# RWKV output normalisation in the late phase: a new order of the interleaved items, and the reciprocal of the group-norm root taken in place

A Trainium2 kernel in raw Bass, reviewed for correctness before it was run.

## The reference

~~~python
import jax, jax.numpy as jnp
from jax import lax
import numpy as np
D_MODEL = 1024
BATCH = 1
SEQ = 512
DEPTH = 1
N_META = 16
HEAD_DIM = 64
SB_HEADS = D_MODEL // (2 * HEAD_DIM)
RW_HEADS = D_MODEL // (2 * HEAD_DIM)
SB_WIDTH = SB_HEADS * HEAD_DIM
RW_WIDTH = RW_HEADS * HEAD_DIM
DECAY_LORA = 64
AAA_LORA = 64
GATE_LORA = 128
RW_SHIFT_WIDTH = 3 * RW_WIDTH + DECAY_LORA + AAA_LORA + GATE_LORA
P_IN = 3 * SB_WIDTH + RW_SHIFT_WIDTH + 2 * D_MODEL
D_FF = -(-8 * D_MODEL // (3 * 256)) * 256
Q_BLOCK = 128
RMS_EPS = 1e-6
GN_EPS = 64e-5
kernel_name = 'hybrid_stickbreak_rwkv7_block'
def rms_norm(x, g):
    xf = x.astype(jnp.float32)
    y = xf * lax.rsqrt(jnp.mean(xf * xf, axis=-1, keepdims=True) + RMS_EPS)
    return (y * g.astype(jnp.float32)).astype(x.dtype)
def token_shift(p, mu):
    prev = jnp.pad(p, ((0, 0), (1, 0), (0, 0)))[:, :-1]
    return p + mu * (prev - p)
def sb_block(q_blk, q_pos, k, v):
    T = k.shape[2]
    z = jnp.einsum('bhqd,bhsd->bhqs', q_blk, k).astype(jnp.float32) * (HEAD_DIM ** -0.5)
    visible = jnp.arange(T)[None, :] < q_pos[:, None]
    neg_log_1m_beta = jnp.where(visible, jax.nn.softplus(z), 0.0)
    between = lax.cumsum(neg_log_1m_beta, axis=3, reverse=True) - neg_log_1m_beta
    weights = jnp.where(visible, jnp.exp(jax.nn.log_sigmoid(z) - between), 0.0)
    return jnp.einsum('bhqs,bhsd->bhqd', weights.astype(v.dtype), v)
def stick_breaking_attention(q, k, v):
    B, T, _ = q.shape
    S = T - N_META
    nb = S // Q_BLOCK
    to_heads = lambda t: t.reshape(B, T, SB_HEADS, HEAD_DIM).transpose(0, 2, 1, 3)
    q, k, v = to_heads(q), to_heads(k), to_heads(v)
    lead = sb_block(q[:, :, :N_META], jnp.arange(N_META), k, v)
    qb = q[:, :, N_META:].reshape(B, SB_HEADS, nb, Q_BLOCK, HEAD_DIM).transpose(2, 0, 1, 3, 4)
    starts = N_META + Q_BLOCK * jnp.arange(nb)
    body = lambda args: sb_block(args[0], args[1] + jnp.arange(Q_BLOCK), k, v)
    out = lax.map(body, (qb, starts))
    out = out.transpose(1, 2, 0, 3, 4).reshape(B, SB_HEADS, S, HEAD_DIM)
    o = jnp.concatenate([lead, out], axis=2)
    return o.transpose(0, 2, 1, 3).reshape(B, T, SB_WIDTH)
def rwkv7_scan(r, decay, k, v, kk, a):
    B, T, H, N = r.shape
    def step(S, inp):
        r_t, w_t, k_t, v_t, kk_t, a_t = inp
        sa = jnp.einsum('bhvk,bhk->bhv', S, -kk_t)
        S = (S * w_t[:, :, None, :] + sa[..., None] * (kk_t * a_t)[:, :, None, :]
             + v_t[..., None] * k_t[:, :, None, :])
        y = jnp.einsum('bhvk,bhk->bhv', S, r_t)
        return S, y
    xs = tuple(jnp.moveaxis(t, 1, 0) for t in (r, decay, k, v, kk, a))
    S0 = jnp.zeros((B, H, N, N), jnp.float32)
    _, ys = lax.scan(step, S0, xs)
    return jnp.moveaxis(ys, 0, 1)
def rwkv7_time_mix(r, k, v, xw, xa, xg, decay_up, decay_base, aaa_up, aaa_base, gate_up,
                   k_k, k_a, r_k, ln_gain, ln_bias):
    B, T, _ = r.shape
    f32 = jnp.float32
    heads = lambda t: t.astype(f32).reshape(B, T, RW_HEADS, HEAD_DIM)
    w_log = -jax.nn.softplus(-(decay_base + jnp.tanh(xw) @ decay_up)) - 0.5
    decay = jnp.exp(-jnp.exp(w_log.astype(f32)))
    a = jax.nn.sigmoid(aaa_base + xa @ aaa_up)
    g = jax.nn.sigmoid(xg) @ gate_up
    kk = heads(k * k_k)
    kk = kk / jnp.maximum(jnp.sqrt(jnp.sum(kk * kk, axis=-1, keepdims=True)), 1e-12)
    k = k * (1.0 + (a - 1.0) * k_a)
    rh, kh, vh, ah = heads(r), heads(k), heads(v), heads(a)
    y = rwkv7_scan(rh, heads(decay), kh, vh, kk, ah)
    mu = jnp.mean(y, axis=-1, keepdims=True)
    var = jnp.mean(jnp.square(y - mu), axis=-1, keepdims=True)
    y = ((y - mu) * lax.rsqrt(var + GN_EPS)).reshape(B, T, RW_WIDTH)
    y = y * ln_gain.astype(f32) + ln_bias.astype(f32)
    bonus = jnp.sum(rh * kh * r_k.astype(f32), axis=-1, keepdims=True) * vh
    y = (y + bonus.reshape(B, T, RW_WIDTH)) * g.astype(f32)
    return y.astype(r.dtype)
def setup_inputs(seed: int = 0) -> dict:
    key = jax.random.key(seed)
    ks = jax.random.split(key, 26)
    nrm = lambda k, shape, s: jax.random.normal(k, shape, jnp.float32) * s
    L = DEPTH
    return {
        'x': nrm(ks[0], (BATCH, SEQ, D_MODEL), 1.0),
        'meta_tokens': nrm(ks[1], (N_META, D_MODEL), 1.0),
        'norm_mix_pre': 1.0 + nrm(ks[2], (L, D_MODEL), 0.05),
        'norm_mix_post': 1.0 + nrm(ks[3], (L, D_MODEL), 0.05),
        'w_in': nrm(ks[4], (L, D_MODEL, P_IN), D_MODEL ** -0.5),
        'rw_shift_mu': jax.random.uniform(ks[5], (L, RW_SHIFT_WIDTH), jnp.float32),
        'rw_decay_up': nrm(ks[6], (L, DECAY_LORA, RW_WIDTH), 0.5 * DECAY_LORA ** -0.5),
        'rw_decay_base': jax.random.uniform(ks[7], (L, RW_WIDTH), jnp.float32, -6.0, -1.0),
        'rw_aaa_up': nrm(ks[8], (L, AAA_LORA, RW_WIDTH), AAA_LORA ** -0.5),
        'rw_aaa_base': nrm(ks[9], (L, RW_WIDTH), 0.1),
        'rw_gate_up': nrm(ks[10], (L, GATE_LORA, RW_WIDTH), GATE_LORA ** -0.5),
        'rw_k_k': 0.85 + nrm(ks[11], (L, RW_WIDTH), 0.1),
        'rw_k_a': 1.0 + nrm(ks[12], (L, RW_WIDTH), 0.1),
        'rw_r_k': nrm(ks[13], (L, RW_HEADS, HEAD_DIM), 0.1),
        'rw_ln_gain': 1.0 + nrm(ks[14], (L, RW_WIDTH), 0.05),
        'rw_ln_bias': nrm(ks[15], (L, RW_WIDTH), 0.02),
        'w_branch_sb': nrm(ks[16], (L, SB_WIDTH, D_MODEL), SB_WIDTH ** -0.5),
        'w_branch_rw': nrm(ks[17], (L, RW_WIDTH, D_MODEL), RW_WIDTH ** -0.5),
        'w_out': nrm(ks[18], (L, D_MODEL, D_MODEL), D_MODEL ** -0.5),
        'norm_ffn_pre': 1.0 + nrm(ks[19], (L, D_MODEL), 0.05),
        'norm_ffn_post': 1.0 + nrm(ks[20], (L, D_MODEL), 0.05),
        'w_ffn_gate': nrm(ks[21], (L, D_MODEL, D_FF), D_MODEL ** -0.5),
        'w_ffn_up': nrm(ks[22], (L, D_MODEL, D_FF), D_MODEL ** -0.5),
        'w_ffn_down': nrm(ks[23], (L, D_FF, D_MODEL), D_FF ** -0.5),
    }
def reference(x, meta_tokens, norm_mix_pre, norm_mix_post, w_in, rw_shift_mu, rw_decay_up,
              rw_decay_base, rw_aaa_up, rw_aaa_base, rw_gate_up, rw_k_k, rw_k_a, rw_r_k,
              rw_ln_gain, rw_ln_bias, w_branch_sb, w_branch_rw, w_out, norm_ffn_pre,
              norm_ffn_post, w_ffn_gate, w_ffn_up, w_ffn_down):
    B = x.shape[0]
    meta = jnp.broadcast_to(meta_tokens[None].astype(x.dtype), (B, N_META, D_MODEL))
    h = jnp.concatenate([meta, x], axis=1)
    cut = [3 * SB_WIDTH, 3 * SB_WIDTH + RW_SHIFT_WIDTH, 3 * SB_WIDTH + RW_SHIFT_WIDTH + D_MODEL]
    rw_cut = [RW_WIDTH, 2 * RW_WIDTH, 3 * RW_WIDTH, 3 * RW_WIDTH + DECAY_LORA,
              3 * RW_WIDTH + DECAY_LORA + AAA_LORA]
    for l in range(DEPTH):
        u = rms_norm(h, norm_mix_pre[l]) @ w_in[l]
        u_sb, u_rw, gate_sb, gate_rw = jnp.split(u, cut, axis=-1)
        sq, sk, sv = jnp.split(u_sb, 3, axis=-1)
        o_sb = stick_breaking_attention(sq, sk, sv)
        u_rw = token_shift(u_rw, rw_shift_mu[l])
        rr, rk, rv, rxw, rxa, rxg = jnp.split(u_rw, rw_cut, axis=-1)
        o_rw = rwkv7_time_mix(rr, rk, rv, rxw, rxa, rxg, rw_decay_up[l], rw_decay_base[l],
                              rw_aaa_up[l], rw_aaa_base[l], rw_gate_up[l], rw_k_k[l], rw_k_a[l],
                              rw_r_k[l], rw_ln_gain[l], rw_ln_bias[l])
        merged = (jax.nn.sigmoid(gate_sb) * (o_sb @ w_branch_sb[l])
                  + jax.nn.sigmoid(gate_rw) * (o_rw @ w_branch_rw[l]))
        h = h + rms_norm(merged @ w_out[l], norm_mix_post[l])
        f = rms_norm(h, norm_ffn_pre[l])
        f = (jax.nn.silu(f @ w_ffn_gate[l]) * (f @ w_ffn_up[l])) @ w_ffn_down[l]
        h = h + rms_norm(f, norm_ffn_post[l])
    return h[:, N_META:]
_drawn_inputs = setup_inputs
def setup_inputs(seed=0):
    import zlib
    import numpy as np
    out = dict(_drawn_inputs(seed))
    spreads = {}
    factors = {'rw_decay_up': 5.002, 'rw_aaa_base': 2.815, 'rw_ln_bias': 5.548}
    for name, (base, spread) in spreads.items():
        noise = np.random.default_rng([zlib.crc32(name.encode()), seed]).standard_normal(out[name].shape)
        drawn = base * np.exp(spread * noise) if base else spread * noise
        out[name] = __import__('jax').numpy.asarray(drawn.astype(out[name].dtype))
    for name, factor in factors.items():
        out[name] = (out[name] * factor).astype(out[name].dtype)
    return out
~~~

## The kernel before

This version passed the check below.

Parts that the change does not touch are left out, as marked.

~~~python
from contextlib import ExitStack
import concourse.bass as bass
from concourse import mybir
F32 = mybir.dt.float32
F32R = mybir.dt.float32r
U8 = mybir.dt.uint8
ALU = mybir.AluOpType
ACT = mybir.ActivationFunctionType
P = 128
D = 1024
SEQ = 512
META = 16
T = META + SEQ
HALF = T // 2
KT = D // P
HD = 64
PAIRS = 4
C = 64
PAD = C - META
NC_ = 1 + SEQ // C
TP = NC_ * C
LEVELS = 6
DFF = 2816
FT = DFF // P
QB = SEQ // P
RMS_EPS = 1e-6
GN_EPS = 64e-5
DEC = 0.6065306597126334
BIG_Z = 40.0
N_ZERO = 4
HIDDEN = -1e30
SQ, SK, SV, RR, RK, RV, XWA, XG, GSB, GRW = 0, 4, 8, 12, 16, 20, 24, 25, 26, 34
V_MU, V_DB, V_AB, V_KK, V_KA, V_RK, V_LG, V_LB = 0, 14, 18, 22, 26, 30, 34, 38
NVEC = 42
K_ID, K_TRI, K_CTRI, K_TM, K_BLK, K_LT, K_LE, K_IST, K_CEN, K_RST = 0, 128, 256, 384, 512, 640, 704, 768, 832, 896
NK = K_RST + T
NB = LEVELS * C
RAW = 4
SPL = 2
BLOCKS = (4, 0, 1, 2, 3)
ORDER = [("xwa", XWA, 0), ("xg", XG, 0)]
for _p in range(PAIRS):
    ORDER += [("r", RR + _p, _p), ("k", RK + _p, _p), ("v", RV + _p, _p), ("sk", SK + _p, _p)]
ORDER += [("sv", SV + _p, _p) for _p in range(PAIRS)] + [("sq", SQ + _p, _p) for _p in range(PAIRS)]
N_IN = len(ORDER)
AHEAD = 3
MERGE = [(kind, _j) for _js in (range(AHEAD, KT), range(AHEAD)) for _j in _js for kind in ("gate_sb", "gate_rw")]
MERGE += [("branch", _j) for _j in range(KT)]
EARLY = 2 * (KT - AHEAD)
PIECES = 2
U_MIX = N_IN
U_OUT = U_MIX + 3 * KT
U_FFN = U_OUT + KT
U_DOWN = U_FFN + 2 * FT
N_UNITS = U_DOWN + FT
N_FFN_LOOP = 2 * FT // RAW
assert U_FFN % SPL == 0 and 2 * FT % RAW == 0 and RAW % SPL == 0
PREP_PE = ["decay", "aaa", "norm"]
PREP_ACT = ["sig", "ksq", "aaa", "inc", "inv", "exc", "rnorm"]
PREP_DVE = ["csum", "max", "recip", "kkn", "a", "bneg", "b", "k_a", "kmod", "rk"]
PREP_POOL = ["csum_x", "kk", "chunk", "r", "k"]
BATCHES = [tuple(range(c, min(c + 2, NC_))) for c in range(0, NC_, 2)]
POST_ITEMS = {"lb": ([], [], [], ["lb0", "lb1", "lb2", "lb3"]),
              "gates": (["gate0", "gate1"], [], [], []),
              "square": ([], ["sq0", "sq1"], [], []),
              "var": (["var0", "var1"], ["root0", "root1"], [], []),
              "recip0": ([], [], ["recip0"], []), "recip1": ([], [], ["recip1"], []),
              "norm": ([], [], ["norm0", "norm1", "add0", "add1"], []),
              "out": ([], ["hi0", "hi1"], ["out0", "out1"], ["lo0", "lo1"])}
LATE = [("osb", 0), ("lb", 0), ("gates", 0), ("gates", 1), ("square", 0), ("unit", 0), ("var", 0), ("unit", 1),
        ("recip0", 0), ("square", 1), ("var", 1), ("unit", 2), ("recip1", 0), ("unit", 3), ("norm", 0), ("recip0", 1),
        ("out", 0), ("unit", 4), ("recip1", 1), ("norm", 1), ("unit", 5), ("out", 1)]
LATE += [("unit", i) for i in range(2 * AHEAD, len(MERGE) - EARLY)]
POST_PE, POST_ACT, POST_DVE, POST_POOL = (
    [("post", r, step) for item, r in LATE if item in POST_ITEMS for step in POST_ITEMS[item][e]] for e in range(4))
OUT_ORDER = (0, 1, 2, 3)
FIRST = 3 * P
WO_FIRST = 2
OUT_BANKS = (6, 0, 2, 4)
DOWN_ORDER = (2, 3, 0, 1)
HELD = 6
U_HELD = N_UNITS - HELD
def tail_steps(lists):
    return [f"{s}{t - i}" for t in range(QB + len(lists) - 1) for i, steps in enumerate(lists)
            if 0 <= t - i < QB for s in steps]
TAIL_1_ACT = ["sq_a0", "sq_b0", "root0", "sq_a1", "sq_b1", "root1", "sq_f0", "root_f0", "sq_f1", "root_f1",
              "sq_a2", "sq_b2", "root2", "sq_f2", "root_f2", "sq_a3", "sq_b3", "root3", "sq_f3", "root_f3"]
TAIL_1 = ["z_b0", "mean0", "z_a0", "z_b1", "mean1", "z_a1", "rec0", "res0", "z_f0", "rec1", "res1", "z_f1",
          "rec_f0", "xn0", "rec_f1", "xn1", "z_b2", "mean2", "z_a2", "rec2", "res2", "z_f2", "rec_f2", "xn2",
          "z_b3", "mean3", "z_a3", "rec3", "res3", "z_f3", "rec_f3", "xn3"]
TAIL_FFN = ["silu", "act", "hi", "lo"]
TAIL_2_ACT = tail_steps([["sq_a", "sq_b", "root"]])
TAIL_2 = tail_steps([["gain_a", "mean_a", "gain_b", "rec", "res_a", "res_b"]])
FFN_AT = len(TAIL_1)
LAST_AT = FFN_AT + FT * len(TAIL_FFN)
def after(steps, n, step):
    return n * len(steps) + steps.index(step) + 1
LAST_C = NC_ - 1
KINDS = {"i": "inv", "s": "seq", "a": "att", "h": "sum", "m": "meta", "g": "gate", "u": "unit"}
def order(text):
    return [(KINDS[t[0]], int(t[1:t.index(".")]), t[t.index(".") + 1:]) for t in text.split()]
def signals(steps):
    return [t for t in steps if t[0] not in ("gate", "unit") or t[2] == "raw"]
ORDER_PE = order("""
i0.A m0.Q i0.L s0.F a0.Q2 s0.RB i0.W1 i0.R0 a0.Q1 g0.G0 i0.Y1 a0.Q0 i0.W2 i0.R1 s0.T1 m1.Q h0.C3 i0.Y2 h0.C2
s0.T0 i0.W3 i0.R2 s0.T2 g0.G1 i0.Y3 a1.Q2 h0.C1 i0.W4 i0.R3 h0.C0 a1.Q1 i0.Y4 h0.C4 i0.W5 i0.R4 a1.Q0 s0.Z i0.Y5
h1.C3 g1.G0 i1.A i1.L h1.C2 s0.SA g1.G1 i1.W1 i1.R0 h1.C1 s0.OUT s0.S i1.Y1 h1.C0 g2.G0 i1.W2 i1.R1 h1.C4 s1.F
i1.Y2 s1.RB g2.G1 i1.W3 s1.T0 s1.T1 s1.T2 i1.R2 h2.C3 a0.O i1.Y3 s1.Z1 s1.Z h2.C2 i1.W4 i1.R3 s1.SA h2.C1 a2.Q2
i1.Y4 s1.OUT1 s1.OUT s1.S i1.W5 i1.R4 h2.C0 a2.Q1 i1.Y5 s2.F s2.RB h2.C4 i2.A i2.L s2.T0 s2.T1 s2.T2 h3.C3 a2.Q0
i2.W1 i2.R0 s2.Z1 s2.Z h3.C2 g3.G0 i2.Y1 s2.SA h3.C1 i2.W2 i2.R1 s2.OUT1 s2.OUT s2.S i2.Y2 h3.C0 g3.G1 h3.C4
s3.F s3.RB i2.W3 i2.R2 h4.C3 g4.G0 h4.C2 i2.Y3 s3.T1 s3.T0 s3.T2 a1.O i2.W4 i2.R3 s3.Z1 s3.Z h4.C1 g4.G1 s3.SA
h4.C0 s3.OUT1 i2.Y4 s3.OUT s3.S i2.W5 i2.R4 h4.C4 a3.Q2 s4.F s4.RB i2.Y5 a3.Q1 s4.T1 s4.T0 s4.T2 i3.A i3.L h5.C3
g5.G0 s4.Z1 s4.Z i3.W1 i3.R0 s4.SA h5.C2 g5.G1 i3.Y1 s4.OUT1 s4.OUT s4.S i3.W2 i3.R1 a3.Q0 s5.F s5.RB i3.Y2
h5.C1 g6.G0 s5.T1 s5.T0 i3.W3 i3.R2 s5.T2 h5.C0 g6.G1 s5.Z1 s5.Z i3.Y3 h5.C4 s5.SA i3.W4 i3.R3 s5.OUT1 s5.OUT
s5.S i3.Y4 g7.G0 s6.F s6.RB i3.W5 i3.R4 h6.C3 g7.G1 s6.T1 s6.T0 s6.T2 i3.Y5 h6.C2 g8.G0 s6.Z1 s6.Z i4.A i4.L
s6.SA h6.C1 s6.OUT1 s6.OUT s6.S i4.W1 i4.R0 h6.C0 s7.F i4.Y1 s7.RB h6.C4 i4.W2 i4.R1 g8.G1 s7.T1 s7.T0 s7.T2
i4.Y2 h7.C3 g9.G0 h7.C2 s7.Z1 s7.Z i4.W3 i4.R2 s7.SA h7.C1 s7.OUT1 i4.Y3 s7.OUT s7.S i4.W4 i4.R3 h7.C0 i4.Y4
s8.F s8.RB h7.C4 i4.W5 i4.R4 s8.T2 a2.O s8.Z1 s8.Z i4.Y5 a3.O s8.SA g9.G1 s8.OUT1 s8.OUT u0.U
""")
ORDER_ACT = order("""
m0.z a0.z2 m0.exp i0.w1 i0.xt0 h0.exp1 a0.z1 h0.ln1 a0.z0 i0.xt1 i0.w2 m0.ln h0.exp0 h0.ln0 i0.xt2 i0.w3 s0.kh
s0.bh m1.z g0.hi h0.w1 a1.z2 i0.xt3 i0.w4 h1.exp1 a1.z1 h1.ln1 i0.xt4 i0.w5 a1.z0 h1.exp0 s0.z h1.ln0 h0.w0
s0.sa h1.w1 g1.hi i1.w1 i1.xt0 h2.exp1 h2.ln1 s0.out h1.w0 i1.xt1 i1.w2 h2.exp0 h2.ln0 a0.wm s1.kh i1.xt2 i1.w3
s1.bh g2.hi a0.o s1.z h2.w1 i1.w4 i1.xt3 s1.sa h3.exp1 a2.z2 h3.ln1 s1.out i1.w5 i1.xt4 a2.z1 h2.w0 h3.exp0
s2.kh s2.bh h3.ln0 i2.xt0 s2.z i2.w1 a2.z0 h3.w1 s2.sa i2.w2 i2.xt1 h4.exp1 s2.out h4.ln1 h3.w0 g3.hi h4.exp0
a1.wm i2.w3 i2.xt2 h4.ln0 m1.exp s3.bh s3.kh m1.ln a1.o h4.w1 s3.z i2.xt3 h5.exp1 h5.ln1 s3.sa i2.w4 g4.hi h4.w0
s3.out i2.xt4 i2.w5 a3.z2 h5.exp0 h5.ln0 s4.kh s4.bh a3.z1 s4.z i3.w1 i3.xt0 s4.sa h5.w1 g5.hi s4.out i3.xt1
i3.w2 a3.z0 h6.exp1 h6.ln1 i3.xt2 s5.bh i3.w3 s5.kh h5.w0 g6.hi s5.z s5.sa i3.xt3 i3.w4 h6.exp0 s5.out h6.ln0
a2.wm i3.w5 i3.xt4 g7.hi s6.kh s6.bh h6.w1 s6.z s6.sa h7.exp1 s6.out i4.xt0 i4.w1 h7.ln1 h6.w0 i4.w2 i4.xt1
h7.exp0 h7.ln0 s7.bh s7.kh g8.hi s7.z i4.w3 s7.sa i4.xt2 h7.w1 s7.out i4.w4 i4.xt3 h7.w0 i4.xt4 i4.w5 a3.wm a2.o
s8.z a3.o s8.sa g9.hi s8.out
""")
ORDER_DVE = order("""
i0.x0 i0.aab m0.min s0.aak s0.arb s0.ark h0.min1 i0.x1 h0.max1 h0.hi1 h0.lo1 h0.min0 m0.max h0.s3 m0.hi i0.x2
h0.s2 m0.lo h0.max0 h0.hi0 h0.lo0 i0.x3 s0.v g0.raw h0.s1 h1.min1 g0.lo h0.s0 i0.x4 h0.s4 h1.min0 h1.max1 h1.hi1
h1.lo1 i0.x5 h1.s3 i1.x0 h1.max0 i1.aab h1.hi0 h1.s2 h1.lo0 s0.decay g1.raw h1.s1 h2.min1 g1.lo i1.x1 h1.s0
h2.max1 h2.hi1 h2.lo1 s0.s h2.min0 h1.s4 i1.x2 s1.ark s1.arb s1.aak h2.max0 g2.raw h2.hi0 h2.s3 h2.lo0 s1.v
g2.lo i1.x3 h2.s2 s1.decay h3.min1 h2.s1 i1.x4 h3.max1 h3.hi1 h3.lo1 s1.s h2.s0 i1.x5 s2.arb s2.aak s2.ark
h3.min0 h2.s4 i2.x0 i2.aab s2.v h3.s3 h3.max0 h3.hi0 h3.lo0 h3.s2 i2.x1 s2.decay h3.s1 h4.min1 i2.x2 s2.s h3.s0
h4.max1 h4.hi1 h4.lo1 g3.raw h4.min0 h3.s4 s3.arb g3.lo h4.s3 s3.aak s3.ark m1.min h4.s2 h4.max0 i2.x3 h4.hi0
s3.v h4.lo0 m1.max m1.hi m1.lo h5.min1 h4.s1 g4.raw h5.max1 s3.decay h4.s0 i2.x4 h5.hi1 h5.lo1 g4.lo s3.s h4.s4
h5.min0 s4.aak s4.arb s4.ark i2.x5 h5.max0 i3.x0 s4.v i3.aab h5.s3 h5.hi0 h5.lo0 s4.decay h5.s2 g5.raw i3.x1
g5.lo s4.s s5.aak s5.arb i3.x2 s5.ark h6.min1 h5.s1 h6.max1 h6.hi1 h6.lo1 h5.s0 s5.v g6.raw i3.x3 g6.lo s5.decay
h6.min0 h5.s4 i3.x4 s5.s h6.max0 s6.ark s6.aak s6.arb h6.s3 h6.hi0 h6.lo0 g7.raw g7.lo i3.x5 s6.v h6.s2 i4.x0
i4.aab s6.decay h6.s1 h7.min1 s6.s h6.s0 i4.x1 s7.arb s7.aak h7.min0 s7.ark h6.s4 h7.max1 h7.hi1 h7.lo1 g8.raw
i4.x2 h7.s3 h7.max0 s7.v h7.hi0 h7.lo0 h7.s2 g8.lo s7.decay h7.s1 i4.x3 s7.s h7.s0 i4.x4 s8.arb s8.ark s8.aak
h7.s4 s8.v i4.x5 g9.raw g9.lo
""")
ORDER_POOL = order("""
i0.ident s0.bh a0.m3 a0.m2 s0.kh a0.m1 a0.m0 a1.m2 a1.m3 a1.m1 i1.ident a1.m0 s1.kh s1.bh a2.m3 a2.m2 i2.ident
a2.m1 s2.bh s2.kh a2.m0 s3.bh s3.kh i3.ident s4.bh s4.kh a3.m3 a3.m2 a3.m1 s5.kh s5.bh a3.m0 s6.bh s6.kh
i4.ident s7.kh s7.bh
""")
MIX_PE, MIX_ACT, MIX_DVE, MIX_POOL = (signals(t) for t in (ORDER_PE, ORDER_ACT, ORDER_DVE, ORDER_POOL))
# ... lines 155 to 158 left out
def build(nc, x, meta, w_in, w_sb, w_rw, w_out, w_g, w_u, w_d, decay_up, aaa_up, gate_up,
          vecs, g_mix_pre, g_mix_post, g_ffn_pre, g_ffn_post, kf, kb, out):
    with ExitStack() as ctx:
        def sem(name):
            return ctx.enter_context(nc.semaphore(name))
# ... lines 164 to 182 left out
        bytes_ = sb("byte_masks", [P, NB], U8)
        vcol = sb("vec_cols", [P, NVEC + 4])
        small = sb("small", [P, 32])
        gup = sb("gate_up_w", [P, 512])
# ... lines 187 to 259 left out
        NS = 1280
# ... lines 261 to 283 left out
        ysq = [sb(f"y_sq{i}", [P, SEQ]) for i in range(2)]
        yrec = [sb(f"y_rec{i}", [P, SEQ]) for i in range(2)]
        yrs = [sb(f"y_rs{i}", [P, SEQ]) for i in range(2)]
        yo = [sb(f"y_o{i}", [P, SEQ]) for i in range(2)]
        yrs += [sb(f"y_rs{i}", [P, SEQ]) for i in range(2, 4)]
        def at(offset, name, shape, dt=F32):
            cursor[0] = offset
# ... lines 291 to 307 left out
        psum = ctx.enter_context(nc.psum_tensor("psum", [P, 8, 512], F32))
# ... lines 309 to 354 left out
        mix_pe, mix_act, mix_dve, mix_pool = (sem(f"mix_{e}") for e in ("pe", "act", "dve", "pool"))
        post_pe, post_act, post_dve, post_pool = (sem(f"post_{e}") for e in ("pe", "act", "dve", "pool"))
        osb_h = sem("osb_h")
        osb_l = sem("osb_l")
# ... lines 359 to 429 left out
        WIDTH = [SEQ - P * j for j in range(QB)]
        OFF = [sum(WIDTH[:j]) for j in range(QB + 1)]
        PART = (slice(0, OFF[2]), slice(OFF[2], NS))
        SPAN = {0: slice(0, OFF[1]), 1: slice(OFF[1], OFF[2]), 2: slice(OFF[2], NS)}
        IB, SB_ = 0, 2
        CBANK, QBANKS, GBANK = 4, (5, 6), 7
        kept = nc.dram_tensor("kept_gates", (EARLY, P, SEQ), F32, kind="Internal").ap()
        kept_bonus = nc.dram_tensor("kept_bonus", (P, PAIRS, SEQ), F32, kind="Internal").ap()
        def cols(c):
            return slice(c * C, (c + 1) * C)
        def head(h):
            return slice(h * C, (h + 1) * C)
        def y_of(p):
            return ar[:, 0, p, C:TP]
        def meta_rows(h):
# ... lines 445 to 507 left out
        def _(pool):
# ... lines 509 to 521 left out
            for p in range(PAIRS):
# ... lines 523 to 527 left out
                pool.wait_ge(shifted, 2 + 3 * p + 2)
                g.tensor_scalar(kkn[:], kp[p % 2][:], vcol[:, V_KK + p:V_KK + p + 1], None,
                                ALU.mult).then_inc(prep_pool, 1)
                pool.wait_ge(prep_act, after(PREP_ACT, p, "inc"))
# ... lines 532 to 570 left out
            g.tensor_sub(osb_lo[:], qT[:], osb_hi[:].bitcast(F32)).then_inc(osb_l, 1)
            for item, r in LATE:
                if item == "lb":
                    pool.wait_ge(bonus_back, 16)
                    for p in range(PAIRS):
                        g.tensor_scalar(bonus[:, p, :], bonus[:, p, :], vcol[:, V_LB + p:V_LB + p + 1], None,
                                        ALU.add).then_inc(post_pool, 1)
                for q in range(2):
                    p = 2 * r + q
                    if item == "out":
                        pool.wait_ge(post_act, upto(POST_ACT, "post", r, f"hi{q}"))
                        g.tensor_sub(orw_lo[:, p, :], yo[q][:], orw_hi[:, p, :].bitcast(F32)).then_inc(post_pool, 1)
        def gate_no(i):
# ... lines 584 to 588 left out
        def _(act):
            s_ = nc.scalar
            def norm_hi(n, width, c0, b=None):
                b = 4 + n % 4 if b is None else b
                for h in range(2):
                    act.wait_ge(n_tp, n + h + 1)
                    s_.activation(h_hi[:, 4 * h:4 * h + 4, c0:c0 + width], quads(b + h, width),
                                  ACT.Copy).then_inc(n_hi, 1)
            def square(i):
                b = BLOCKS[i]
                n = META if b == 4 else P
# ... lines 600 to 607 left out
            s_.activation(small[:, 31:32], small[:, 5:6], ACT.Sqrt).then_inc(n_rs, 1)
            square(0)
            for i in range(len(BLOCKS)):
                if i + 1 < len(BLOCKS):
                    square(i + 1)
                root(i)
                if i == 2:
# ... lines 615 to 620 left out
            act.wait_ge(vec_tp, 1)
            s_.activation(vcol[:, 0:NVEC], psum[:, 7, 0:NVEC], ACT.Copy).then_inc(vec_ok, 1)
            n_shift = 0
            for u, (kind, f, p) in enumerate(ORDER):
# ... lines 625 to 650 left out
                if q in range(PAIRS) and step == 0:
# ... lines 652 to 654 left out
                    s_.activation(halves(sig_w[:]), both(4), ACT.Sigmoid,
                                  bias=vcol[:, V_DB + q:V_DB + q + 1]).then_inc(prep_act, 1)
                    act.wait_ge(shifted, 2 + 3 * q + 2)
                    s_.activation(ksq[:], kp[q % 2][:], ACT.Square,
                                  scale=vcol[:, V_KK + q:V_KK + q + 1]).then_inc(prep_act, 1)
                if q in range(PAIRS) and step == 1:
                    act.wait_ge(prep_pe, after(PREP_PE, q, "aaa"))
                    s_.activation(halves(a_gate[:]), both(6), ACT.Sigmoid,
                                  bias=vcol[:, V_AB + q:V_AB + q + 1]).then_inc(prep_act, 1)
                    if q:
                        act.wait_ge(prep_pool, after(PREP_POOL, q - 1, "k"))
# ... lines 666 to 680 left out
            for kind, n, s in ORDER_ACT:
# ... lines 682 to 735 left out
                if kind == "att":
# ... lines 737 to 746 left out
                    if s == "o":
                        act.wait_ge(mix_pe, upto(MIX_PE, "att", n, "O"))
                        s_.activation(qT[:, n, :], bank(QBANKS[1]), ACT.Copy).then_inc(mix_act, 1)
            for kind, i in LATE:
                if kind == "osb":
                    act.wait_ge(mix_act, len(MIX_ACT))
                    act.wait_ge(mix_pool, len(MIX_POOL))
                    act.wait_ge(mix_pe, len(MIX_PE))
                    act.wait_ge(eps_ok, 2)
                    s_.activation(osb_hi[:], qT[:], ACT.Copy).then_inc(osb_h, 1)
                if kind == "square":
                    for q in range(2):
                        if i:
                            act.wait_ge(post_pe, upto(POST_PE, "post", i - 1, f"var{q}"))
                        s_.activation(ysq[q][:], y_of(2 * i + q), ACT.Square).then_inc(post_act, 1)
                if kind == "var":
                    for q in range(2):
                        act.wait_ge(post_pe, upto(POST_PE, "post", i, f"var{q}"))
                        s_.activation(yrs[2 * i + q][:], bank(6 + q), ACT.Sqrt, bias=small[:, 7:8],
                                      scale=1.0 / HD).then_inc(post_act, 1)
                if kind == "out":
                    for q in range(2):
                        act.wait_ge(post_dve, upto(POST_DVE, "post", i, f"out{q}"))
                        s_.activation(orw_hi[:, 2 * i + q, :], yo[q][:], ACT.Copy).then_inc(post_act, 1)
                if kind == "unit":
                    u = U_MIX + EARLY + i
                    what, j = MERGE[EARLY + i]
# ... lines 774 to 857 left out
        def _(dve):
# ... lines 859 to 865 left out
            def mean(i):
# ... lines 867 to 870 left out
                dve.wait_ge(n_dve, 2 * i + 2)
                v_.reciprocal(small[:, 16 + b:17 + b], small[:, 8 + b:9 + b]).then_inc(n_dve, 1)
            v_.memset(small[:, 6:7], RMS_EPS).then_inc(eps_ok, 1)
            v_.memset(small[:, 7:8], GN_EPS).then_inc(eps_ok, 1)
# ... lines 875 to 890 left out
            dve.wait_ge(vec_ok, 1)
            v_.tensor_scalar(vcol[:, NVEC:NVEC + PAIRS], vcol[:, V_KA:V_KA + PAIRS], -1.0, 1.0,
                             ALU.mult, ALU.add).then_inc(vec_ok, 1)
            dve.wait_ge(vec_ok, 2)
            dve.wait_ge(edge, 9)
            n_shift = 0
            for u, (kind, f, p) in enumerate(ORDER):
                if kind in ("xwa", "xg", "r", "k", "v"):
# ... lines 899 to 908 left out
                    mu = V_MU + f - RR
                    v_.scalar_tensor_tensor(dst, diff[:], vcol[:, mu:mu + 1], st[:, 1:T + 1],
                                            ALU.mult, ALU.add).then_inc(shifted, 1)
                    n_shift += 1
# ... lines 913 to 924 left out
                if q in range(PAIRS) and step == 1:
                    dve.wait_ge(prep_pe, after(PREP_PE, q, "norm"))
                    v_.tensor_scalar(halves(ksq[:]), both(4), 1e-24, None, ALU.max).then_inc(prep_dve, 1)
                    dve.wait_ge(prep_dve, after(PREP_DVE, q, "max"))
                    v_.reciprocal(rnorm[:], ksq[:]).then_inc(prep_dve, 1)
                if q in range(PAIRS) and step == 2:
                    dve.wait_ge(prep_pool, after(PREP_POOL, q, "kk"))
# ... lines 932 to 938 left out
                    if q:
                        dve.wait_ge(prep_pool, after(PREP_POOL, q - 1, "k"))
                        dve.wait_ge(bonus_pe, q)
                    v_.tensor_scalar(kmod[:], a_gate[:], vcol[:, V_KA + q:V_KA + q + 1],
                                     vcol[:, NVEC + q:NVEC + q + 1], ALU.mult, ALU.add).then_inc(prep_dve, 1)
                    dve.wait_ge(prep_dve, after(PREP_DVE, q, "k_a"))
                    v_.tensor_mul(kmod[:], kmod[:], kp[q % 2][:]).then_inc(prep_dve, 1)
                    dve.wait_ge(prep_dve, after(PREP_DVE, q, "kmod"))
                    v_.scalar_tensor_tensor(rkp[:], rp[q % 2][:], vcol[:, V_RK + q:V_RK + q + 1], kmod[:],
                                            ALU.mult, ALU.mult).then_inc(prep_dve, 1)
            dve.wait_ge(mix_zero, N_ZERO)
# ... lines 950 to 975 left out
                    if s == "ark":
                        v_.tensor_tensor(by_side(ark[:]), sides(SB_, 0, 2, P, C, P), sides_of(st_le, 2), ALU.mult).then_inc(mix_dve, 1)
                    if s == "arb":
                        v_.tensor_tensor(by_side(arb[:]), sides(SB_, 256, 2), sides_of(st_le, 2), ALU.mult).then_inc(mix_dve, 1)
                    if s == "v":
                        dve.wait_ge(mix_pe, upto(MIX_PE, "seq", c, "T2"))
                        if c != LAST_C:
                            dve.wait_ge(mix_act, last_of(MIX_ACT, "seq", c, ("bh", "kh")))
                        v_.tensor_copy(by_side(v_tm[:]), sides(SB_, 256, 2)).then_inc(mix_dve, 1)
                    if s == "decay":
                        dve.wait_ge(mix_pe, upto(MIX_PE, "seq", c, "SA"))
                        pcb = pc[:, :, c:c + 1].to_broadcast([P, PAIRS, C])
                        v_.tensor_tensor(z_st[:], s_st[:], pcb, ALU.mult).then_inc(mix_dve, 1)
                    if s == "s":
                        dve.wait_ge(mix_act, upto(MIX_ACT, "seq", c, "out"))
                        dve.wait_ge(mix_dve, upto(MIX_DVE, "seq", c, "decay"))
                        v_.tensor_tensor(by_side(s_st[:]), sides(SB_, 128, 2), by_side(z_st[:]), ALU.add).then_inc(mix_dve, 1)
                if kind == "gate":
                    if s == "raw":
                        if n >= 2:
                            dve.wait_ge(gate_kept[n % 2], 16 * (n // 2))
                        dve.wait_ge(w_used, U_MIX + n + 1)
                        v_.tensor_copy(gate_raw[n % 2][:], bank(GBANK)).then_inc(mix_dve, 1)
                    else:
                        lo_unit(dve, U_MIX + n + 2)
                if kind == "meta":
                    if s == "min":
                        dve.wait_ge(mix_act, upto(MIX_ACT, "meta", n, "z"))
                        if n:
                            dve.wait_ge(mix_pe, upto(MIX_PE, "sum", 4 * n - 1, "C4"))
                        v_.tensor_scalar(spm_[:], zm[n][:], BIG_Z, None, ALU.min).then_inc(mix_dve, 1)
                    if s == "max":
                        dve.wait_ge(mix_act, upto(MIX_ACT, "meta", n, "ln"))
                        v_.tensor_tensor(spm_[:], spm_[:], zm[n][:], ALU.max).then_inc(mix_dve, 1)
                    if s == "hi":
                        dve.wait_ge(mix_dve, upto(MIX_DVE, "meta", n, "max"))
                        v_.tensor_copy(spm_hi[:], spm_[:]).then_inc(mix_dve, 1)
                    if s == "lo":
                        dve.wait_ge(mix_dve, upto(MIX_DVE, "meta", n, "hi"))
                        v_.tensor_sub(spm_lo[:], spm_[:], spm_hi[:].bitcast(F32)).then_inc(mix_dve, 1)
                if kind == "sum":
                    p = h // 2
                    z_h = zs[p % 2][:, h % 2, :]
                    if s == "min1":
                        dve.wait_ge(mix_act, upto(MIX_ACT, "att", p, "z2"))
                        dve.wait_ge(mix_pool, last_of(MIX_POOL, "att", p, ("m2", "m3")))
                        if h:
                            dve.wait_ge(mix_pe, upto(MIX_PE, "sum", h - 1, "C1"))
                        v_.tensor_scalar(sp_[:, PART[1]], z_h[:, PART[1]], BIG_Z, None, ALU.min).then_inc(mix_dve, 1)
                    if s == "min0":
                        dve.wait_ge(mix_act, last_of(MIX_ACT, "att", p, ("z0", "z1")))
                        dve.wait_ge(mix_pool, last_of(MIX_POOL, "att", p, ("m0", "m1")))
                        if h:
                            dve.wait_ge(mix_pe, upto(MIX_PE, "sum", h - 1, "C4"))
                        v_.tensor_scalar(sp_[:, PART[0]], z_h[:, PART[0]], BIG_Z, None, ALU.min).then_inc(mix_dve, 1)
                    if s[:3] == "max":
                        part = PART[int(s[3])]
                        dve.wait_ge(mix_act, upto(MIX_ACT, "sum", h, f"ln{s[3]}"))
                        v_.tensor_tensor(sp_[:, part], sp_[:, part], z_h[:, part], ALU.max).then_inc(mix_dve, 1)
                    if s[:2] == "hi":
                        part = PART[int(s[2])]
                        dve.wait_ge(mix_dve, upto(MIX_DVE, "sum", h, f"max{s[2]}"))
                        v_.tensor_copy(sp_hi[:, part], sp_[:, part]).then_inc(mix_dve, 1)
                    if s[:2] == "lo":
                        part = PART[int(s[2])]
                        dve.wait_ge(mix_dve, upto(MIX_DVE, "sum", h, f"hi{s[2]}"))
                        v_.tensor_sub(sp_lo[:, part], sp_[:, part], sp_hi[:, part].bitcast(F32)).then_inc(mix_dve, 1)
                    if s[0] == "s":
                        j = int(s[1])
                        dve.wait_ge(mix_pe, upto(MIX_PE, "sum", h, f"C{j}"))
                        if j < QB:
                            d = z_h[:, OFF[j]:OFF[j] + WIDTH[j]]
                            v_.tensor_tensor(d, d, psum[:, CBANK, SEQ - WIDTH[j]:SEQ], ALU.subtract).then_inc(mix_dve, 1)
                        else:
                            d = zm[h // 4][meta_rows(h), :]
                            v_.tensor_tensor(d, d, psum[meta_rows(h), CBANK, :], ALU.subtract).then_inc(mix_dve, 1)
            for kind, i in LATE:
                if kind in ("recip0", "recip1"):
                    q = int(kind[5])
                    dve.wait_ge(post_act, upto(POST_ACT, "post", i, f"root{q}"))
                    if i:
                        dve.wait_ge(post_dve, upto(POST_DVE, "post", i - 1, f"norm{q}"))
                    v_.reciprocal(yrec[q][:], yrs[2 * i + q][:]).then_inc(post_dve, 1)
                if kind == "norm":
                    for q in range(2):
                        p = 2 * i + q
                        dve.wait_ge(post_dve, upto(POST_DVE, "post", i, f"recip{q}"))
                        v_.scalar_tensor_tensor(y_of(p), y_of(p), vcol[:, V_LG + p:V_LG + p + 1], yrec[q][:],
                                                ALU.mult, ALU.mult).then_inc(post_dve, 1)
                    for q in range(2):
                        p = 2 * i + q
                        dve.wait_ge(post_dve, upto(POST_DVE, "post", i, f"norm{q}"))
                        dve.wait_ge(post_pool, upto(POST_POOL, "post", 0, f"lb{p}"))
                        v_.tensor_add(y_of(p), y_of(p), bonus[:, p, :]).then_inc(post_dve, 1)
                if kind == "out":
                    for q in range(2):
                        dve.wait_ge(post_dve, upto(POST_DVE, "post", i, f"add{q}"))
                        dve.wait_ge(post_pe, upto(POST_PE, "post", i, f"gate{q}"))
                        if i:
                            dve.wait_ge(post_pool, upto(POST_POOL, "post", i - 1, f"lo{q}"))
                        v_.tensor_mul(yo[q][:], bank(2 + 2 * i + q), y_of(2 * i + q)).then_inc(post_dve, 1)
                if kind == "unit":
                    u = U_MIX + EARLY + i
                    what, j = MERGE[EARLY + i]
                    lo_unit(dve, u + 2)
                    if u == U_OUT - 1:
                        for k in range(2, 2 + WO_FIRST):
                            lo_unit(dve, U_OUT + k)
                    if what == "branch":
                        n = 2 * j
                        dve.wait_ge(w_used, u + 1)
                        dve.wait_ge(gate_out, n + 2)
                        if j:
                            dve.wait_ge(mrg_dve, 4 * j)
                        b = 2 + 2 * (j % 2)
                        v_.tensor_mul(mrg_t[0][:], bank(b), sig_t[n % (2 * AHEAD)][:]).then_inc(mrg_dve, 1)
                        v_.tensor_mul(mrg_t[1][:], bank(b + 1), sig_t[(n + 1) % (2 * AHEAD)][:]).then_inc(mrg_dve, 1)
                        dve.wait_ge(mrg_dve, 4 * j + 2)
                        v_.tensor_add(mrg_t[0][:], mrg_t[0][:], mrg_t[1][:]).then_inc(mrg_dve, 1)
                        dve.wait_ge(mrg_hi, j + 1)
                        v_.tensor_sub(mg_lo[:, j, :], mrg_t[0][:], mg_hi[:, j, :].bitcast(F32)).then_inc(mrg_dve, 1)
            for k in range(2 + WO_FIRST, KT):
                lo_unit(dve, U_OUT + k)
            def inverse(b, roots):
                dve.wait_ge(tail_act, roots)
                v_.reciprocal(small[:, 24 + b:25 + b], small[:, 16 + b:17 + b]).then_inc(tail_dve, 1)
            def out_gain(n):
                b = OUT_ORDER[n]
                if n < QB - 1:
                    dve.wait_ge(blocks_done, n + 1)
                else:
                    dve.wait_ge(w_used, U_FFN)
                v_.tensor_mul(ztok[b][:, 512:D], bank(OUT_BANKS[b] + 1), grows[:, 0, 512:D]).then_inc(tail_dve, 1)
                dve.wait_ge(tail_act, TAIL_1_ACT.index(f"sq_a{n}") + 1)
                v_.tensor_scalar(small[:, 12 + b:13 + b], small[:, b:b + 1], 1.0 / D, RMS_EPS,
                                 ALU.mult, ALU.add).then_inc(tail_dve, 1)
                v_.tensor_mul(ztok[b][:, 0:512], bank(OUT_BANKS[b]), grows[:, 0, 0:512]).then_inc(tail_dve, 1)
            def out_norm(n):
                b = OUT_ORDER[n]
                inverse(b, TAIL_1_ACT.index(f"root{n}") + 1)
                dve.wait_ge(tail_dve, TAIL_1.index(f"rec{n}") + 1)
                v_.scalar_tensor_tensor(resid[:, b, :], ztok[b][:], small[:, 24 + b:25 + b], resid[:, b, :],
                                        ALU.mult, ALU.add).then_inc(tail_dve, 1)
                dve.wait_ge(tail_dve, TAIL_1.index(f"res{n}") + 1)
                v_.tensor_mul(ztok[b][:], resid[:, b, :], grows[:, 1, :]).then_inc(tail_dve, 1)
            def ffn_norm(n):
                b = OUT_ORDER[n]
                inverse(b, TAIL_1_ACT.index(f"root_f{n}") + 1)
                dve.wait_ge(tail_dve, TAIL_1.index(f"rec_f{n}") + 1)
                v_.tensor_scalar(ztok[b][:], ztok[b][:], small[:, 24 + b:25 + b], None, ALU.mult).then_inc(tail_dve, 1)
            def out_lo(n):
                norm_lo(10 + 2 * n, P, P * OUT_ORDER[n], OUT_BANKS[OUT_ORDER[n]])
            dve.wait_ge(rows_in, 48)
            out_gain(0)
            out_gain(1)
            dve.wait_ge(resid_in, 16 * QB)
            out_norm(0)
            out_norm(1)
            ffn_norm(0)
            ffn_norm(1)
            out_gain(2)
            out_lo(0)
            out_lo(1)
            out_norm(2)
            lo_unit(dve, U_FFN)
            lo_unit(dve, U_FFN + 1)
            ffn_norm(2)
            out_lo(2)
# ... lines 1144 to 1186 left out
        def _(pe):
# ... lines 1188 to 1317 left out
            LAST = LEVELS - 1
            for kind, n, s in ORDER_PE:
                c = h = n
                if kind == "gate":
# ... lines 1322 to 1327 left out
                    if j == PIECES - 1:
                        mm.then_inc(w_used, 1)
                if kind == "unit":
                    pe.wait_ge(w_split, U_MIX + EARLY + 1)
                    pe.wait_ge(mix_dve, upto(MIX_DVE, "inv", len(BATCHES) - 1, f"x{LAST}"))
# ... lines 1333 to 1463 left out
                if kind == "att" and s == "O":
# ... lines 1465 to 1480 left out
                    mm.then_inc(mix_pe, 1)
            for kind, i in LATE:
                if kind == "osb":
                    pe.wait_ge(mix_act, len(MIX_ACT))
                    pe.wait_ge(mix_dve, len(MIX_DVE))
                if kind == "var":
                    for q in range(2):
                        pe.wait_ge(post_act, upto(POST_ACT, "post", i, f"sq{q}"))
                        if i:
                            pe.wait_ge(post_act, upto(POST_ACT, "post", i - 1, f"root{q}"))
                        t_.matmul(bank(6 + q), blk, ysq[q][:], start=True, stop=True).then_inc(post_pe, 1)
                if kind == "gates":
                    for q in range(2):
                        f0 = (2 * i + q) * P
                        t_.matmul(bank(2 + 2 * i + q), gup[:, f0:f0 + P], sg[:, META:T], start=True, stop=True).then_inc(post_pe, 1)
                if kind == "unit":
                    u = U_MIX + EARLY + i
                    what, j = MERGE[EARLY + i]
# ... lines 1499 to 1501 left out
                    if what == "branch":
# ... lines 1503 to 1508 left out
                        if j == 0:
                            pe.wait_ge(post_dve, len(POST_DVE))
                            pe.wait_ge(post_pool, len(POST_POOL))
                        products(u, PAIRS, [(bank(b + 1), (0, SEQ))], orw_hi, orw_lo, range(PAIRS)).then_inc(w_used, 1)
# ... lines 1513 to 1619 left out
def kernel(**inputs):
# ... lines 1621 to 1636 left out
    args = [nc.dram_tensor(f"in_{n}", v.shape, mybir.dt.from_np(v.dtype), kind="ExternalInput").ap()
            for n, v in arrays.items()]
    out = nc.dram_tensor("out", (SEQ, D), F32, kind="ExternalOutput").ap()
# ... lines 1640 to 1643 left out
~~~

## The change

The late phase interleaves the RWKV group-norm, bonus and gating steps with the last merge-gate units. The change pulls the second pair's square and reciprocal forward, so that both pairs finish their normalisation before unit 4. To free the reciprocals from waiting on the first pair's `norm`, each one is written back into its own `yrs` tile, of which there are already four, in place of the two shared `yrec` tiles.

~~~diff
--- before.py
+++ after.py
@@ -66,11 +66,11 @@
               "var": (["var0", "var1"], ["root0", "root1"], [], []),
               "recip0": ([], [], ["recip0"], []), "recip1": ([], [], ["recip1"], []),
               "norm": ([], [], ["norm0", "norm1", "add0", "add1"], []),
               "out": ([], ["hi0", "hi1"], ["out0", "out1"], ["lo0", "lo1"])}
-LATE = [("osb", 0), ("lb", 0), ("gates", 0), ("gates", 1), ("square", 0), ("unit", 0), ("var", 0), ("unit", 1),
-        ("recip0", 0), ("square", 1), ("var", 1), ("unit", 2), ("recip1", 0), ("unit", 3), ("norm", 0), ("recip0", 1),
-        ("out", 0), ("unit", 4), ("recip1", 1), ("norm", 1), ("unit", 5), ("out", 1)]
+LATE = [("osb", 0), ("lb", 0), ("gates", 0), ("gates", 1), ("square", 0), ("unit", 0), ("var", 0), ("square", 1),
+        ("recip0", 0), ("recip1", 0), ("unit", 1), ("var", 1), ("recip0", 1), ("recip1", 1), ("unit", 2), ("norm", 0),
+        ("out", 0), ("unit", 3), ("norm", 1), ("out", 1), ("unit", 4), ("unit", 5)]
 LATE += [("unit", i) for i in range(2 * AHEAD, len(MERGE) - EARLY)]
 POST_PE, POST_ACT, POST_DVE, POST_POOL = (
     [("post", r, step) for item, r in LATE if item in POST_ITEMS for step in POST_ITEMS[item][e]] for e in range(4))
 OUT_ORDER = (0, 1, 2, 3)
@@ -1052,16 +1052,15 @@
             for kind, i in LATE:
                 if kind in ("recip0", "recip1"):
                     q = int(kind[5])
                     dve.wait_ge(post_act, upto(POST_ACT, "post", i, f"root{q}"))
-                    if i:
-                        dve.wait_ge(post_dve, upto(POST_DVE, "post", i - 1, f"norm{q}"))
-                    v_.reciprocal(yrec[q][:], yrs[2 * i + q][:]).then_inc(post_dve, 1)
+                    y = yrs[2 * i + q][:]
+                    v_.reciprocal(y, y).then_inc(post_dve, 1)
                 if kind == "norm":
                     for q in range(2):
                         p = 2 * i + q
                         dve.wait_ge(post_dve, upto(POST_DVE, "post", i, f"recip{q}"))
-                        v_.scalar_tensor_tensor(y_of(p), y_of(p), vcol[:, V_LG + p:V_LG + p + 1], yrec[q][:],
+                        v_.scalar_tensor_tensor(y_of(p), y_of(p), vcol[:, V_LG + p:V_LG + p + 1], yrs[p][:],
                                                 ALU.mult, ALU.mult).then_inc(post_dve, 1)
                     for q in range(2):
                         p = 2 * i + q
                         dve.wait_ge(post_dve, upto(POST_DVE, "post", i, f"norm{q}"))
~~~

## The check

The check is the build for the chip, then a run in the instruction-level simulator with its race detector on. The run must end, and the outputs must be finite and agree with the reference within bounds. The ways it can end:

A. it passes
B. a data race: two accesses to the same memory (SBUF, PSUM or DRAM) that nothing orders, a PSUM bank conflict among them
C. a semaphore race: a wait that different increments can meet, or an increment or clear that is not ordered with a wait and can change what the wait sees
D. deadlock or hang: instructions wait on each other for ever, whether the build finds the cycle, the simulator stops, or the run times out
E. NaN or inf turns up in an output or on the way
F. wrong values: finite, but they differ from the reference by more than the check allows
G. a read of memory that was never written or still holds another tile's data, or an access out of bounds
H. the build refuses the kernel: no space, an operand or instruction that the hardware rules do not allow, or a check of the builder such as low-precision accumulation
I. the chip stops the program with an error

## The review, before the run

**Counts.** The new `LATE` holds the same 22 leading items, with units 0 to 5 still ascending. The `POST_*` lists are rebuilt from it, and every visible partial wait uses `upto`.
- `POST_DVE` is now recip0(0), recip1(0), recip0(1), recip1(1) at 1–4, norm/add(0) at 5–8, out(0) at 9–10, norm/add(1) at 11–14 and out(1) at 15–16.
- The DVE loop emits exactly that, so `pe.wait_ge(post_dve, len(POST_DVE))` sees 16.
- `post_act` totals 12, `post_pool` 8 and `post_pe` 8. Each semaphore is incremented by one engine, in list order.

**`yrs` in place.**
- ACT writes `yrs[2i+q]` in root{q}. The reciprocal waits on `post_act` for that root.
- `norm` reads `yrs[p]`, with p = 2i+q, after `dve.wait_ge(post_dve, upto(POST_DVE, "post", i, f"recip{q}"))`.
- That same-engine wait is needed: the Trainium skill's "VectorE: DVE Perf Modes" says the drain does not make a read after a write safe. It is present.
- Source and destination are the identical pattern, so no element is overwritten before it is read.

**The removed wait.** `norm{q}` of pair 0 guarded only the shared `yrec[q]`. Pair 1 now uses `yrs[2]` and `yrs[3]`, which pair 0 never touches. `yrec` is left allocated and unused. The other orders that might have leaned on this wait are explicit: add waits on norm, out waits on add, and out(1) waits on `lo{q}` of pair 0 before it rewrites `yo[q]`. Pool's lo follows ACT's hi, so both readers of `yo` are covered.

**`ysq` and banks 6/7.** square(1) now follows var(0) directly. ACT still waits on `var{q}` of pair 0 before it overwrites `ysq[q]`. PE var(1) waits on sq{q}(1) and on root{q}(0) before it rewrites `bank(6 + q)`. No write overlaps the root's read.

**`y_of`.** `norm` writes in place only after recip, root, var and sq of the same q, so the square has already read the tile. The earlier square(1) reads pairs 2 and 3, while norm(0) writes 0 and 1.

**Banks 2–5.** `out` reads `bank(2 + 2 * i + q)`; branch 0 later writes banks 2 and 3. Branch 0 is unit 6, whose low split DVE produces in item unit 4 (`lo_unit(dve, u + 2)`). Both `out` items now precede unit 4; formerly out(1) came after unit 5. The new order puts more distance here.

**Deadlock.** Among PE, ACT, DVE and Pool, which walk the same list, a cycle needs a wait on a later item, or waits on each other's steps within the same item.
- PE unit i needs the split from DVE item i−2.
- PE unit 3 needs DVE unit 1, behind recip(0) and so root(0), which follows PE var(0).
- PE unit 4 needs DVE unit 2, behind recip(1), root(1) and PE var(1), which precedes PE unit 2.
- PE unit 5 needs DVE unit 3, behind out(0), which needs Pool's `lb`.
- PE unit 6 needs DVE unit 4, behind out(1), which needs lo(0), hi(0) and out(0).

All of these point backwards.

**Least trusted place.** There are two, both in parts not shown.
- The SBUF regions are laid out by hand (`cursor[0] = offset`), and `yrs` now lives until `norm`. In unit terms only `yrs[0]` lives longer, from after unit 1 to after unit 2. `yrs[3]` is released earlier than before, ahead of unit 4. The neighbouring `yrec` used to live past unit 4, so a reuse gated between those points is improbable.
- `lb` waits on `bonus_back`, and norm(0) now needs it before DVE unit 3 instead of before unit 4. This would hang only if the bonus load were queued behind a weight load that needs the split of unit 5. `lb` is the second late item, so such a late load is unlikely.

**Numerics and build.** The arithmetic is the same, on the same fp32 values. The new local `y` meets no visible other use of that name, and the operands keep their shape and dtype.

Chances: A 91%, B 3%, C 1%, D 2%, E 0.5%, F 1%, G 0.5%, H 0.5%, I 0.5%.

Forecast: A

## The result

The version passed the check.

## An earlier try

An earlier version of this change deadlocked:

~~~text
DeadlockException: Deadlock detected!
simulate(): machine quiescent with 13 timeline(s) still parked — deadlock:
  core 0 I-1401: parked on SemWait { wait: SyncWait { sync_type: semaphore, id: 150, ant_name: Some("post_dve"), wait_mode: sem_ge_imm, wait_value: Some(9), wait_reg: None }, receive_overhead_ns: 8 }
  core 0 I-1403: parked on DeviceAcquire { device: Engine { engine: Activation, component: WAIT_STAGE }, role: OTHER, parts: DeviceParts { mask: 65535, mode: 0 } }
  core 0 I-1405: parked on DeviceAcquire { device: Engine { engine: Activation, component: WAIT_STAGE }, role: OTHER, parts: DeviceParts { mask: 65535, mode: 0 } }
  core 0 I-1407: parked on DeviceAcquire { device: Engine { engine: Activation, component: WAIT_STAGE }, role: OTHER, parts: DeviceParts { mask: 65535, mode: 0 } }
  core 0 I-2493: parked on SemWait { wait: SyncWait { sync_type: semaphore, id: 150, ant_name: Some("post_dve"), wait_mode: sem_ge_imm, wait_value: Some(5), wait_reg: None }, receive_overhead_ns: 7 }
  core 0 I-2495: parked on DeviceAcquire { device: Engine { engine: DVE, component: WAIT_STAGE }, role: OTHER, parts: DeviceParts { mask: 65535, mode: 0 } }
[cut]
~~~

From that version to this one:

~~~diff
--- before.py
+++ after.py
@@ -1047,26 +1047,25 @@
                             d = z_h[:, OFF[j]:OFF[j] + WIDTH[j]]
                             v_.tensor_tensor(d, d, psum[:, CBANK, SEQ - WIDTH[j]:SEQ], ALU.subtract).then_inc(mix_dve, 1)
                         else:
                             d = zm[h // 4][meta_rows(h), :]
                             v_.tensor_tensor(d, d, psum[meta_rows(h), CBANK, :], ALU.subtract).then_inc(mix_dve, 1)
             for kind, i in LATE:
                 if kind in ("recip0", "recip1"):
                     q = int(kind[5])
                     dve.wait_ge(post_act, upto(POST_ACT, "post", i, f"root{q}"))
-                    if i:
-                        dve.wait_ge(post_dve, upto(POST_DVE, "post", i - 1, f"norm{q}"))
-                    v_.reciprocal(yrec[q][:], yrs[2 * i + q][:]).then_inc(post_dve, 1)
+                    y = yrs[2 * i + q][:]
+                    v_.reciprocal(y, y).then_inc(post_dve, 1)
                 if kind == "norm":
                     for q in range(2):
                         p = 2 * i + q
                         dve.wait_ge(post_dve, upto(POST_DVE, "post", i, f"recip{q}"))
-                        v_.scalar_tensor_tensor(y_of(p), y_of(p), vcol[:, V_LG + p:V_LG + p + 1], yrec[q][:],
+                        v_.scalar_tensor_tensor(y_of(p), y_of(p), vcol[:, V_LG + p:V_LG + p + 1], yrs[p][:],
                                                 ALU.mult, ALU.mult).then_inc(post_dve, 1)
                     for q in range(2):
                         p = 2 * i + q
                         dve.wait_ge(post_dve, upto(POST_DVE, "post", i, f"norm{q}"))
                         dve.wait_ge(post_pool, upto(POST_POOL, "post", 0, f"lb{p}"))
                         v_.tensor_add(y_of(p), y_of(p), bonus[:, p, :]).then_inc(post_dve, 1)
                 if kind == "out":
                     for q in range(2):
                         dve.wait_ge(post_dve, upto(POST_DVE, "post", i, f"add{q}"))
~~~

## Which parts matter

Each of these was run through the same check:

- the change without its part at lines 70 to 72 (from `LATE = [("osb", 0), ("lb", 0), ("gates", 0), ("gates", 1), ("square", `) of the kernel before: passed the check
- the change without its part at lines 1056 to 1058 (from `if i:`) of the kernel before: deadlocked ("DeadlockException: Deadlock detected! / simulate(): machine quiescent with 13 timeline(s) still parked — deadlock: /   core 0 I-1401: parked on SemWait { wait: SyncWait { sync_type: semaphore, id: 150, ant_name: Some("post_dve"), wait_mode: sem_ge_imm, wait_value: Some(9), wait_reg: None }, receive_overhead_ns: 8 }")
- the change without its part at lines 1063 to 1063 (from `v_.scalar_tensor_tensor(y_of(p), y_of(p), vcol[:, V_LG + p:V_LG + p + `) of the kernel before: read memory that it had not written, or went out of bounds ("RuntimeError: Attempt to read data for sbuf tensor y_rec0_165 (id: 122) accessed memory that's potentially conflicting with /   - arb_129 (line 172, ")

## Why

**The removed wait had to go with the new order, and the earlier try decides this.** Counted from the new `LATE`, `POST_DVE` runs recip0(0)=1, recip1(0)=2, recip0(1)=3, recip1(1)=4, norm0(0)=5, norm1(0)=6, add(0)=7–8, out(0)=9–10.

The earlier try had this order but kept `dve.wait_ge(post_dve, upto(POST_DVE, "post", i - 1, f"norm{q}"))`. In DVE's code order the waiter, recip0(1), stands third. The holder, norm0(0), stands fifth in the same stream.

DVE therefore waits for `post_dve` to reach 5 with only 2 increments issued ahead of it. The tool shows a wait on `post_dve` with `wait_value: Some(5)`, with a later instruction held at the DVE `WAIT_STAGE`.

The add step of pair 0 also waits for 5, but norm0(0) is issued ahead of it and would meet it. That leaves recip0(1). ACT's wait for 9 is hi0(0) waiting for out0(0), a consequence and not the cause. The values 5 and 9 also confirm that `upto` gives these list positions.

Leaving out only lines 1056 to 1058 restores that wait, and with it the write into `yrec[q]`, and gives a deadlock message with the same first parked wait.

**The wait can go because the shared tile went.** With `yrec[q]`, recip0(1) would overwrite pair 0's reciprocal before norm0(0) reads it. With `v_.reciprocal(y, y)` on `yrs[2 * i + q]`, pair 0 uses tiles 0 and 1 and pair 1 uses tiles 2 and 3. Dropping the wait while keeping `yrec` would expose that overwrite; this was not run.

**Writer and reader must move together.** The consumer now reads `yrs[p][:]`. Leaving out that part makes `norm` read a `yrec` that nothing writes. The tool refuses the read of `y_rec0_165` as `potentially conflicting with` `arb_129`.

Reading `yrs[q]` in place of `yrs[p]` would give pair 1 the reciprocals of pair 0, finite and wrong; this was not run.

**Inside a tile.** The reciprocal waits on ACT's root through `post_act`. `norm` waits on `recip{q}` through `post_dve`, although both run on DVE. Source and destination are the same pattern in full.

The run without the `LATE` part passed, so the in-place tiles also hold under the old order. The check found no collision of their life up to `norm` with another SBUF user in either order.

**Earlier square(1) and var(1).** **Earlier square(1), and var(1) after it.** ACT overwrites `ysq[q]` only after `act.wait_ge(post_pe, upto(POST_PE, "post", i - 1, f"var{q}"))`, which is 5 or 6. PE rewrites `bank(6 + q)` only after root{q}(0), `post_act` 3 or 4, and sq{q}(1), 5 or 6. Each awaited step belongs to an item that stands earlier in `LATE` than the waiting one, so these waits form no cycle. ACT raises `post_act` in list order, so the wait for 5 or 6 already includes the root's increment at 3 or 4, and the separate root wait adds nothing here.

**`yo` reuse.** out(1) still waits on `lo{q}` of pair 0, and Pool's lo waits on ACT's hi. Both readers are finished before the rewrite.

**Not settled.** No run removes any one of the waits on `var{q}`, root{q}, sq{q} or `lo{q}`. The hand-laid SBUF offsets and the path of `bonus_back` lie in omitted lines; the passing runs are the only evidence that they are safe. No timing is shown, so whether the new order is faster is open.

## On a chip

The in-place fp32 reciprocal is the new access: the Trainium skill's "VectorE: DVE Perf Modes" describes damage where an output partially overlaps its input, and here the two patterns are identical, but no chip run is shown. PE and ACT share banks 6 and 7, and the code orders them by semaphores on the matmul and the activation themselves. Whether the new order saves time on a chip rests on nothing shown.

## The review in hindsight

The forecast was right. The deciding step was the paragraph on the removed wait: it "guarded only the shared `yrec[q]`", and pair 1 now uses tiles that pair 0 never touches. The `recip{q}` check in the paragraph before it tied the new reader to the new writer. The runs with a part left out bear on those two links.

One gap is real. The review treats the removal as permitted and does not say that the new order makes it necessary. Its own counts held the answer: recip0(1) at 3 and norm0(0) at 5 in one DVE stream, so the old wait would have blocked its own engine. Its rule that "a cycle needs a wait on a later item" was applied to the remaining waits, not to the deleted one.

Its two least trusted places, SBUF lifetime and `bonus_back`, were reasonable doubts about omitted lines. The passing check did not bear them out.

## What to carry to other kernels

When interleaved work is reordered, list each engine's stream with its semaphore positions and compare every wait with the place where it is issued. A wait whose count needs a later step of the same in-order engine, on a semaphore that nothing else raises, can never be met. If such a wait protected a shared buffer, give each trip its own buffer, check what else the wait ordered before dropping it, and move the writer and every reader together; a reader left on the old tile reads a tile that its writer no longer fills.
